# A change to a kernel

A Trainium2 kernel in Tile. Each change is traced through the code before it is run; then its result is given, and at the end why.

## The inputs

From the reference program:

~~~python
D_MODEL = 1024
BATCH = 1
SEQ = 256
DEPTH = 2
GRID_W = 64
CTX_LEN = 256
ATT_HEADS = 8
ATT_HEAD_DIM = 64
ATT_QK_DIM = ATT_HEADS * 2 * ATT_HEAD_DIM
ATT_V_DIM = ATT_HEADS * 2 * ATT_HEAD_DIM
Q_BLOCK = 128
ROPE_BASE = 10000.0
ROPE_PAIRS = ATT_HEAD_DIM // 4
SSD_D_INNER = 2 * D_MODEL
SSD_HEAD_DIM = 64
SSD_HEADS = SSD_D_INNER // SSD_HEAD_DIM
SSD_GROUPS = 8
SSD_STATE = 128
SSD_CONV = 5
SSD_CHUNK = 128
SSD_CONV_DIM = SSD_D_INNER + 2 * SSD_GROUPS * SSD_STATE
D_FF = 4 * D_MODEL
N_BRANCH = 2
N_MOD = 6
IN_DIM = 2 * ATT_QK_DIM + ATT_V_DIM + SSD_D_INNER + SSD_CONV_DIM + 2 * SSD_HEADS + N_BRANCH * D_MODEL
kernel_name = 'hybrid_diffattn_ssd_dit_trunk'
~~~

The reference program's inputs, by name, type and shape:

~~~text
x: float32 [1, 256, 1024]
c: float32 [1, 1024]
ctx: float32 [1, 256, 1024]
c_ctx: float32 [1024]
ada_w: float32 [2, 1024, 6144]
ada_b: float32 [2, 6144]
norm_mix_g: float32 [2, 1024]
w_in: float32 [2, 1024, 11328]
conv_w: float32 [2, 5, 4096]
conv_b: float32 [2, 4096]
dt_bias_f: float32 [2, 32]
dt_bias_b: float32 [2, 32]
a_log_f: float32 [2, 32]
a_log_b: float32 [2, 32]
ssd_d: float32 [2, 32]
ssd_norm_g: float32 [2, 2048]
lambda_q1: float32 [2, 64]
lambda_k1: float32 [2, 64]
lambda_q2: float32 [2, 64]
lambda_k2: float32 [2, 64]
attn_subln_g: float32 [2, 128]
w_attn_o: float32 [2, 1024, 1024]
w_ssd_o: float32 [2, 2048, 1024]
w_out: float32 [2, 1024, 1024]
norm_mlp_g: float32 [2, 1024]
w_mlp1: float32 [2, 1024, 4096]
w_mlp2: float32 [2, 4096, 1024]
final_norm_g: float32 [1024]
~~~

## The kernel

This version passes the check below. Parts that the changes do not touch are left out, as marked.

~~~python
import math
from contextlib import ExitStack
import numpy as np
import concourse.bass as bass
import concourse.tile as tile
from concourse import mybir
from concourse._compat import with_exitstack
F32 = mybir.dt.float32
F32R = mybir.dt.float32r
BF16 = mybir.dt.bfloat16
I32 = mybir.dt.int32
AF = mybir.ActivationFunctionType
ALU = mybir.AluOpType
AX = mybir.AxisListType
PSUM = bass.MemoryType.PSUM
DRAM = bass.MemoryType.DRAM
P = 128
D = 1024
KD = D // P
SEQ = 256
TOK = 512
NT = 4
DEPTH = 2
G = 8
HPG = 4
HD = 64
KF = 4
NV = 8 + 8 + 16 + 160 + 32 + 16 + 1 + 48
VB = 288
@with_exitstack
def trunk(ctx, tc, x_in, c_in, c_col, ada_w, wt, wb, pv, rows, consts, fin_g, out):
    nc = tc.nc
    V, A, PE, GP = nc.vector, nc.scalar, nc.tensor, nc.gpsimd
    pool = lambda name, bufs=1, **kw: ctx.enter_context(tc.tile_pool(name=name, bufs=bufs, **kw))
# ... lines 35 to 38 left out
    dp = pool("dp", space=DRAM)
    pp = pool("pp", bufs=3, space=PSUM)
    pm = pool("pm", bufs=5, space=PSUM)
    onecol = cp.tile([P, 1], F32, name="onecol")
    V.memset(onecol, 1.0)
    cact_d = dp.tile([P, 2, D], F32, name="cact_d")
    modcs = []
    for l in range(DEPTH):
        modcs.append(cp.tile([P, 48, 2], F32, name=f"modc{l}"))
    def S_tile(i, n=TOK):
        return sp.tile([P, n], F32, tag=f"S{i}", name=f"S{i}")
    def raw_tile(src, n):
        raw = wp.tile([P, n], F32, tag="raw", name="raw", bufs=3)
        nc.sync.dma_start(raw, src)
        return raw
    def load_w(src, n=D, split=False):
        raw = raw_tile(src, n)
        hi = wp.tile([P, n], F32R, tag="whi", name="whi", bufs=3)
        A.copy(hi, raw)
        lo = wp.tile([P, n], F32R, tag="wlo", name="wlo", bufs=3)
        m = n // 2 if split else n
        GP.tensor_sub(lo[:, :m], raw[:, :m], hi[:, :m].bitcast(F32))
        if split:
            V.tensor_sub(lo[:, m:], raw[:, m:], hi[:, m:].bitcast(F32))
        return hi, lo
    def mm3(ps, w, xs, cols, first=True, last=True):
        hi, lo = w
        c = slice(*cols)
        nk = len(xs)
        for k, (xh, xl) in enumerate(xs):
            ks = slice(k * P, (k + 1) * P)
            PE.matmul(ps[:, c], lhsT=hi[:, ks], rhs=xh[:, c], start=first and k == 0, stop=False)
            PE.matmul(ps[:, c], lhsT=hi[:, ks], rhs=xl[:, c], start=False, stop=False)
            PE.matmul(ps[:, c], lhsT=lo[:, ks], rhs=xh[:, c], start=False, stop=last and k == nk - 1)
    def rsqrt_small(pl, y, x, shp):
        t = pl.tile(shp, F32, tag="nwt", name="nwt", bufs=2)
        V.tensor_scalar(t.bitcast(I32), x.bitcast(I32), 1, None, op0=ALU.logical_shift_right)
        V.tensor_scalar(y.bitcast(I32), t.bitcast(I32), -1.0, float(0x5F3759DF), op0=ALU.mult, op1=ALU.add)
        V.tensor_scalar(x, x, -0.5, None, op0=ALU.mult)
        for _ in range(3):
            V.tensor_mul(t, y, y)
            V.tensor_mul(t, t, x)
            V.scalar_tensor_tensor(out=y, in0=t, scalar=1.5, in1=y, op0=ALU.add, op1=ALU.mult)
    def rstd_bc(pl, parts, T, scale, eps, table=False):
        nt = T // P
        pss = []
        for t in range(nt):
            pss.append(pm.tile([P, 1], F32, tag="m", name="ps_ss"))
        for i, a in enumerate(parts):
            for t in range(nt):
                PE.matmul(pss[t], lhsT=a[:, t * P:(t + 1) * P], rhs=onecol, start=i == 0, stop=i == len(parts) - 1)
        m = pl.tile([P, nt], F32, tag="nm", name="nm", bufs=2)
        y = pl.tile([P, nt], F32, tag="ny", name="ny", bufs=2)
        for t in range(nt):
            V.tensor_scalar(m[:, t:t + 1], pss[t], scale, eps, op0=ALU.mult, op1=ALU.add)
        if table:
            r = pl.tile([P, nt], F32, tag="nr", name="nr", bufs=2)
            A.activation(r, m, AF.Sqrt)
            V.tensor_scalar(m, m, -0.5, None, op0=ALU.mult)
            V.reciprocal(y, r)
            V.tensor_mul(r, y, y)
            V.tensor_mul(r, r, m)
            V.scalar_tensor_tensor(out=y, in0=r, scalar=1.5, in1=y, op0=ALU.add, op1=ALU.mult)
        else:
            rsqrt_small(pl, y, m, [P, nt])
        pb = pm.tile([P, T], F32, tag="m", name="ps_bc")
        for t in range(nt):
            PE.matmul(pb[:, t * P:(t + 1) * P], lhsT=y[:, t:t + 1].to_broadcast([P, P]), rhs=ident,
                      start=True, stop=True)
        return pb
    def sumsq(pl, accs, src, T, f):
        if f == 0:
            A.activation(accs, src, AF.Square)
            return [accs]
        sq = pl.tile([P, T], F32, tag="sq", name="sq", bufs=2)
        A.activation(sq, src, AF.Square)
        if f == KD - 1:
            return [accs, sq]
        V.tensor_add(accs, accs, sq)
        return [accs]
    def ada(pl, ca, l, tiles, streams, split=(), load=None):
        for f in tiles:
            raw = (load or raw_tile)(ada_w[l, f], D)
            for s in streams:
                jt = "jka" if f in split else "jkv"
                junk = pl.tile([P, D], BF16, tag=jt, name=jt)
                if f in split:
                    pr = pl.tile([P, D], F32, tag="prod", name="prod", bufs=3)
                    GP.tensor_mul(pr, raw, ca[:, s, :])
                    A.activation(junk, pr, AF.Copy, scale=0.5, accum_out=modcs[l][:, f, s:s + 1])
                else:
                    V.tensor_tensor_reduce(out=junk, in0=raw, in1=ca[:, s, :], scale=0.5, scalar=0.0,
                                           op0=ALU.mult, op1=ALU.add, accum_out=modcs[l][:, f, s:s + 1])
    def ada_bias(l, f0, f1, ns):
        V.tensor_tensor(modcs[l][:, f0:f1, 0:ns], modcs[l][:, f0:f1, 0:ns],
                        pvs[l][:, 241 + f0:241 + f1].unsqueeze(2).to_broadcast([P, f1 - f0, ns]), op=ALU.add)
    def h_tiles():
        hs = []
        for k in range(KD):
            hi = hp.tile([P, TOK], F32R, tag=f"hh{k}", name=f"hh{k}")
            lo = hp.tile([P, TOK], F32R, tag=f"hl{k}", name=f"hl{k}")
            hs.append((hi, lo))
        return hs
    def make_h(pl, hs, xs, rb, aff, bof, s, k):
        a, b = s * SEQ, s * SEQ + SEQ
        t = pl.tile([P, SEQ], F32, tag="ht", name="ht", bufs=3)
        V.tensor_mul(t, xs[k][:, a:b], rb)
        V.tensor_scalar(t, t, aff[:, k, s:s + 1], bof[:, k, s:s + 1], op0=ALU.mult, op1=ALU.add)
        hi, lo = hs[k]
        A.copy(hi[:, a:b], t)
        GP.tensor_sub(lo[:, a:b], t, hi[:, a:b].bitcast(F32))
    def affine(l, f0, g0, ns):
        a = npool.tile([P, KD, 2], F32, tag=f"aff{f0}{l}", name=f"aff{f0}{l}")
        V.scalar_tensor_tensor(out=a[:, :, 0:ns], in0=modcs[l][:, f0:f0 + 8, 0:ns], scalar=1.0,
                               in1=pvs[l][:, g0:g0 + 8].unsqueeze(2).to_broadcast([P, KD, ns]), op0=ALU.add, op1=ALU.mult)
        return a
    npool = ctx.enter_context(tc.tile_pool(name="np", bufs=1))
    cst = cp.tile([P, 8 * P + 544], F32, name="cst")
    ident, Um, Lm, SLm, SUm, ones = (cst[:, i * P:(i + 1) * P] for i in range(6))
    Uc, Lc = cst[:, 6 * P + 544:7 * P + 544], cst[:, 7 * P + 544:8 * P + 544]
    cos = cst[:, 6 * P:6 * P + 256]
    sin = cst[:, 6 * P + 256:6 * P + 512]
    ind = cst[:, 6 * P + 512:6 * P + 544]
    pvs = []
    for l in range(DEPTH):
        pvs.append(cp.tile([P, NV], F32, name=f"pv{l}"))
    fing = cp.tile([P, KD], F32, name="fing")
    def load_consts():
        nc.sync.dma_start(cst[:, P:], consts[:, P:])
        nc.sync.dma_start(pvs[1], pv[1])
        nc.sync.dma_start(fing, fin_g)
    def v_mm(psv, toks, k, hi, lo, r, n):
        xh, xl = hs[k]
        for t in toks:
            ts_ = slice(t * P, (t + 1) * P)
            ps = psv[t]
            PE.matmul(ps[:, :n], lhsT=xh[:, ts_], rhs=hi[:, r], start=k == 0, stop=False)
            PE.matmul(ps[:, :n], lhsT=xl[:, ts_], rhs=hi[:, r], start=False, stop=False)
            PE.matmul(ps[:, :n], lhsT=xh[:, ts_], rhs=lo[:, r], start=False, stop=k == KD - 1)
    def v_ps(t):
        return pm.tile([P, TOK], F32, tag="m", name="ps_v")
    t1 = ctx.enter_context(tc.tile_pool(name="t1", bufs=1))
    parts = []
    with tc.tile_pool(name="t0", bufs=1) as t0:
        cact = t0.tile([P, 2, D], F32, name="cact")
        orow = t0.tile([1, P], F32, name="orow")
        V.memset(orow, 1.0)
        crs = []
        for s in range(2):
            cr = t0.tile([1, D], F32, name=f"cr{s}")
            nc.sync.dma_start(cr, c_in[s:s + 1, :])
            crs.append(cr)
        ccol = t0.tile([P, KD, 2], F32, name="ccol")
        nc.sync.dma_start(ccol, c_col)
        def early_raw(l, f):
            raw = t0.tile([P, D], F32, tag="eraw", name="eraw", bufs=11)
            nc.sync.dma_start(raw, ada_w[l, f])
            return raw
        scl, sft, wvs = {}, {}, {}
        scl[0] = early_raw(0, 8)
        xs = []
        for k in range(KD):
            t = S_tile(k)
            nc.sync.dma_start(t, x_in[:, k, :])
            xs.append(t)
        nc.sync.dma_start(ident, consts[:, 0:P])
        nc.sync.dma_start(pvs[0], pv[0])
        for s in range(2):
            for h in range(2):
                hs_ = slice(h * 512, h * 512 + 512)
                pc = pp.tile([P, 512], F32, tag="pp", name="ps_c")
                PE.matmul(pc, lhsT=orow, rhs=crs[s][:, hs_], start=True, stop=True)
                ct = t0.tile([P, 512], F32, tag="ct", name="ct", bufs=2)
                A.activation(ct, pc, AF.Tanh, scale=0.5)
                V.scalar_tensor_tensor(out=cact[:, s, hs_], in0=ct, scalar=1.0, in1=pc, op0=ALU.add, op1=ALU.mult)
        cth = t0.tile([P, KD, 2], F32, name="cth")
        A.activation(cth, ccol, AF.Tanh, scale=0.5)
        V.tensor_scalar(ccol, ccol, 0.5, None, op0=ALU.mult)
        V.scalar_tensor_tensor(out=ccol, in0=cth, scalar=1.0, in1=ccol, op0=ALU.add, op1=ALU.mult)
        for k in range(KD):
            sq = t0.tile([P, TOK], F32, tag="sq", name="sq", bufs=8)
            A.activation(sq, xs[k], AF.Square)
            parts.append(sq)
        def ttr(k):
            for s in range(2):
                junk = t0.tile([P, D], BF16, tag="jkv", name="jkv")
                V.tensor_tensor_reduce(out=junk, in0=scl[k], in1=cact[:, s, :], scale=0.5, scalar=0.0,
                                       op0=ALU.mult, op1=ALU.add, accum_out=modcs[0][:, 8 + k, s:s + 1])
        ttr(0)
        rb = rstd_bc(t0, parts, TOK, 1.0 / D, 1e-6, table=True)
        rbs2 = [rb[:, 0:SEQ], rb[:, SEQ:TOK]]
        ng0, ab0 = pvs[0][:, 0:8], pvs[0][:, 241:257]
        gb = t0.tile([P, KD], F32, name="gb")
        V.scalar_tensor_tensor(out=gb, in0=ab0[:, 8:16], scalar=1.0, in1=ng0, op0=ALU.add, op1=ALU.mult)
        aff1 = npool.tile([P, KD, 2], F32, name="aff0")
        hs = h_tiles()
        def loads(k):
            sft[k] = early_raw(0, k)
            if k:
                scl[k] = early_raw(0, 8 + k)
            w = t0.tile([P, 512], F32, tag="wraw", name="wraw", bufs=8)
            nc.sync.dma_start(w, wb[0, :, k * 512:(k + 1) * 512])
            wvs[k] = w
        def shift(k):
            ps = pp.tile([P, 2], F32, tag="pp", name="ps_ad")
            for q in range(KD):
                PE.matmul(ps, lhsT=sft[k][:, q * P:(q + 1) * P], rhs=ccol[:, q, :], start=q == 0, stop=q == KD - 1)
            V.tensor_scalar(modcs[0][:, k, :], ps, ab0[:, k:k + 1], None, op0=ALU.add)
        for k in range(KD):
            loads(k)
        load_consts()
        nc.sync.dma_start(cact_d, cact)
        v0 = [v_ps(t) for t in range(NT)]
        shift(0)
        for k in range(KD):
            if k:
                ttr(k)
            V.tensor_scalar(aff1[:, k, :], modcs[0][:, 8 + k, :], ng0[:, k:k + 1], gb[:, k:k + 1], op0=ALU.mult, op1=ALU.add)
            for s in range(2):
                make_h(t1, hs, xs, rbs2[s], aff1, modcs[0][:, 0:8, :], s, k)
            hi = wp.tile([P, 512], F32R, tag="whi", name="whi", bufs=3)
            A.copy(hi, wvs[k])
            lo = wp.tile([P, 512], F32R, tag="wlo", name="wlo", bufs=3)
            GP.tensor_sub(lo, wvs[k], hi.bitcast(F32))
            if k + 1 < KD:
                shift(k + 1)
            v_mm(v0, range(NT), k, hi, lo, slice(0, 512), 512)
    x_spill = [x_in[:, k, :] for k in range(KD)]
    for l in range(DEPTH):
        full = l < DEPTH - 1
        T = TOK if full else SEQ
# ... lines 270 to 272 left out
        widx = [0]
        def next_w(split=False):
            i = widx[0]
            widx[0] += 1
            return load_w(wt[l, i], split=split)
        lay = ExitStack()
        lp = lay.enter_context(tc.tile_pool(name=f"lp{l}", bufs=1))
        pvl = pvs[l]
        nmg, nlg, sng = pvl[:, 0:8], pvl[:, 8:16], pvl[:, 16:32]
        cw, cb, dch, subg = pvl[:, 32:192], pvl[:, 192:224], pvl[:, 224:240], pvl[:, 240:241]
        modc = modcs[l]
        def h_ctx():
            for k in range(KD):
                make_h(t1, hs, xs, rbs2[1], aff1, modc[:, 0:8, :], 1, k)
        if l:
            x_spill = []
            for k in range(KD):
                d = dp.tile([P, T], F32, tag=f"xd{k}", name=f"xd{k}")
                nc.sync.dma_start(d, xs[k][:, :T])
                x_spill.append(d)
        ph = ExitStack()
        wk = ph.enter_context(tc.tile_pool(name=f"wk{l}", bufs=1))
        def tmp(tag="th", bufs=2, n=TOK):
            return wk.tile([P, n], F32, tag=tag, name=tag, bufs=bufs)
        rowt = tmp("es", 4)[:, 0:384]
        nc.sync.dma_start(rowt, rows[l])
        lamp = tmp("es", 4)[:, 0:128].rearrange("p (a c) -> p a c", a=2)
        rl = rowt[:, 128:384].rearrange("p (a b c) -> p a b c", a=2, b=2)
        V.tensor_mul(lamp, rl[:, :, 0, :], rl[:, :, 1, :])
        lams = wk.tile([P, 2], F32, name="lams")
        V.tensor_reduce(lams, lamp, axis=AX.X, op=ALU.add)
        A.activation(lams, lams, AF.Exp)
        neglam = wk.tile([P, 1], F32, name="neglam")
        V.scalar_tensor_tensor(out=neglam, in0=lams[:, 1:2], scalar=-lam_init, in1=lams[:, 0:1],
                               op0=ALU.add, op1=ALU.subtract)
        subs = wk.tile([P, 1], F32, name="subs")
        V.tensor_scalar(subs, subg, 1.0 - lam_init, None, op0=ALU.mult)
        u = tmp("rw", 1)[:, :NT * 64].rearrange("p (t h) -> p t h", t=NT)
        vt = [[None, None] for _ in range(NT)]
        def vtile(t, half):
            vt[t][half] = S_tile(2 * t + half)
            return vt[t][half]
        def v_half0(toks_):
            v0 = {t: v_ps(t) for t in toks_}
            for k in range(0, KD, 2):
                hi, lo = load_w(wb[l, :, k * 512:(k + 2) * 512], split=True)
                for i in range(2):
                    v_mm(v0, toks_, k + i, hi, lo, slice(i * 512, i * 512 + 512), 512)
            for t in toks_:
                A.copy(vtile(t, 0), v0[t])
        if l == 0:
            for t in range(NT):
                A.copy(vtile(t, 0), v0[t])
        else:
            v_half0((0, 1))
            h_ctx()
            v_half0((2, 3))
        for j in range(2):
            psv = {t: (pm if t % 2 else pp).tile([P, TOK], F32, tag="m" if t % 2 else "pp", name="ps_v") for t in range(NT)}
            for a, b in ((0, 3), (3, 6), (6, 8)):
                o = KD * 512 + j * KD * VB + a * VB
                hi, lo = load_w(wb[l, :, o:o + (b - a) * VB], n=(b - a) * VB, split=True)
                for k in range(a, b):
                    v_mm(psv, range(NT), k, hi, lo, slice((k - a) * VB, (k - a + 1) * VB), VB)
# ... lines 337 to 343 left out
        def t256(tag, bufs):
            return tmp(tag, bufs)[:, :NT * 64].rearrange("p (t h) -> p t h", t=NT)
# ... lines 346 to 348 left out
        V.scalar_tensor_tensor(out=e, in0=u, scalar=-1.0, in1=u, op0=ALU.mult, op1=ALU.max)
        A.activation(e, e, AF.Exp, scale=-1.0)
        V.tensor_scalar(s2, e, 2.0, None, op0=ALU.add)
# ... lines 352 to 358 left out
        V.tensor_scalar(u, u, 0.0, None, op0=ALU.max)
        V.tensor_scalar(e, e, 2.0, None, op0=ALU.mult)
        V.tensor_mul(dt, dt, e)
        V.tensor_add(dt, dt, u)
        ea = wk.tile([P, 64], F32, name="ea")
# ... lines 364 to 367 left out
        ecs = wk.tile([P, NT, 64], F32, name="ecs")
        wst = wk.tile([P, NT, 64], F32, name="wst")
        cdec = wk.tile([P, NT, 64], F32, name="cdec")
        for dst, mf, mb in ((ecs, Um, Lm), (wst, SLm, SUm), (cdec, ones, ones)):
            ps = pm.tile([P, NT, 64], F32, tag="m", name="ps_cs")
# ... lines 373 to 376 left out
        for d in range(2):
            ps = pm.tile([P, NT, P], F32, tag="m", name="ps_ct")
# ... lines 379 to 383 left out
            csr = wk.tile([P, NT, P], F32R, name=f"csr{d}")
# ... lines 385 to 387 left out
            lt = wk.tile([P, NT, P], F32R, name=f"lt{d}")
# ... lines 389 to 397 left out
        V.tensor_scalar(ecs, ecs, 0.5, None, op0=ALU.mult)
        dt4 = wk.tile([P, NT, 64], F32, name="dt4")
        V.tensor_scalar(dt4, dt, 0.25, None, op0=ALU.mult)
        dch5 = wk.tile([P, 16], F32, name="dch5")
        V.tensor_scalar(dch5, dch, 0.5, None, op0=ALU.mult)
        sng5 = lp.tile([P, 16], F32, name="sng5")
        V.tensor_scalar(sng5, sng, 0.5, None, op0=ALU.mult)
        ssacc = npool.tile([P, TOK], F32, tag="acc", name="ssacc")[:, :T]
        yz_d, att_d = [], []
        def proj(n, split=False, name="ps_p"):
            w = next_w(split)
            ps = pp.tile([P, TOK], F32, tag="pp", name=name)
            mm3(ps, w, hs, (0, n))
            return ps
        def conv_silu(ps, wi, n, tag, bufs):
            ns = n // SEQ
            a = wk.tile([P, TOK], F32, tag=tag, name=tag, bufs=bufs)
# ... lines 415 to 427 left out
        def mixer(g, x2, b2, c2, qts):
            half, hc = g // 4, (g % 4) * P
            s0a = wk.tile([P, 4], F32, tag="s0a", name="s0a", bufs=2)
            ssa = wk.tile([P, 4], F32, tag="ssa", name="ssa", bufs=2)
            osb = wk.tile([P, 4, P], F32, tag="osb", name="osb", bufs=1)
# ... lines 433 to 435 left out
            def span(t):
                return (0, TOK) if t < 2 else (SEQ, SEQ)
            def scores(t):
                koff, nk = span(t)
                es = []
                mx = wk.tile([P, 4], F32, tag="mx", name="mx", bufs=4)
                for c in range(2):
                    ps = pm.tile([P, TOK], F32, tag="m", name="ps_sc")
# ... lines 444 to 460 left out
            def atr(t):
                koff, nk = span(t)
                pt = pm.tile([P, TOK], F32, tag="m", name="ps_at")
                for kt in range(nk // P):
                    PE.transpose(pt[:, kt * P:(kt + 1) * P], ets[t][:, kt * P:(kt + 1) * P], ident)
                aT = tmp("aT", 2)
                A.copy(aT[:, :nk], pt[:, :nk])
                ats[t] = aT
            def pvm(t):
                koff, nk = span(t)
                po = pm.tile([P, P], F32, tag="m", name="ps_o")
                for kt in range(nk // P):
                    PE.matmul(po, lhsT=ats[t][:, kt * P:(kt + 1) * P], rhs=vt[kt + koff // P][half][:, hc:hc + P],
                              start=kt == 0, stop=kt == nk // P - 1)
                A.activation(osb[:, t, :], po, AF.Square, accum_out=ssa[:, t:t + 1])
                A.copy(osb[:, t, :], po)
            def onorm():
                n = slice(0, ntq)
                y = wk.tile([P, 4], F32, tag="ya", name="ya", bufs=2)
                V.scalar_tensor_tensor(out=s0a[:, n], in0=s0a[:, n], scalar=1e-6, in1=s0a[:, n], op0=ALU.mult, op1=ALU.mult)
                V.scalar_tensor_tensor(out=s0a[:, n], in0=ssa[:, n], scalar=1.0 / P, in1=s0a[:, n], op0=ALU.mult, op1=ALU.add)
                rsqrt_small(wk, y[:, n], s0a[:, n], [P, ntq])
                for t in tq:
                    A.activation(osb[:, t, :], osb[:, t, :], AF.Copy, scale=y[:, t:t + 1])
            def oT():
                pt = pm.tile([P, TOK], F32, tag="m", name="ps_oT")
                for t in tq:
                    PE.transpose(pt[:, t * P:(t + 1) * P], osb[:, t, :], ident)
                if g % 2 == 0:
                    att_d.append(dp.tile([P, 2, T], F32, tag=f"att{g // 2}", name=f"att{g // 2}"))
                ao = tmp("yz", 1)
                A.activation(ao[:, :T], pt[:, :T], AF.Copy, scale=subs)
                nc.sync.dma_start(att_d[g // 2][:, g % 2, :], ao[:, :T])
            xtok = wk.tile([P, NT, 2 * P], F32, tag="xtok", name="xtok")
            btok = wk.tile([P, NT, P], F32, tag="btok", name="btok")
# ... lines 496 to 498 left out
            ysb = wk.tile([P, ntq, HPG, HD], F32, tag="ysb", name="ysb")
            y1 = wk.tile([P, 2, T], F32, tag="y1", name="y1")
            def toks():
                for i in range(2):
                    pt = pm.tile([P, NT, P], F32, tag="m", name="ps_xt")
                    for t in range(NT):
                        PE.transpose(pt[:, t, :], x2[i][:, t * P:(t + 1) * P], ident)
                    A.mul(xtok[:, :, i * P:(i + 1) * P], pt, 0.5)
                pt = pm.tile([P, NT, P], F32, tag="m", name="ps_bt")
                for t in range(NT):
                    PE.transpose(pt[:, t, :], b2[:, t * P:(t + 1) * P], ident)
                A.mul(btok, pt, 0.5)
            def xdec(t, d):
                xd = wk.tile([P, HPG, HD], F32, tag="xd", name="xd", bufs=2)
                V.tensor_tensor(xd, xtok[:, t, :].rearrange("p (h e) -> p h e", h=HPG),
                                wst[:, t, hf if d == 0 else hb].unsqueeze(2).to_broadcast([P, HPG, HD]), op=ALU.mult)
                xds[t, d] = xd
            def state(t, d, nxt):
                ps = pm.tile([P, HPG, HD], F32, tag="m", name="ps_st")
                PE.matmul(ps, lhsT=btok[:, t, :], rhs=xds[t, d], start=True, stop=True)
                hh = hf if d == 0 else hb
                if nxt not in Hs:
                    Hs[nxt] = wk.tile([P, 2, HPG, HD] if nxt < 2 else [P, HPG, HD], F32, tag=f"H{nxt}", name=f"H{nxt}")
                H = Hv(nxt, d)
                if t == (2, 3)[d]:
                    A.copy(H, ps)
                else:
                    V.tensor_tensor(H, Hv(t, d), cdec[:, t, hh].unsqueeze(2).to_broadcast([P, HPG, HD]), op=ALU.mult)
                    V.tensor_add(H, H, ps)
            def Hv(t, d):
                return Hs[t][:, d] if t < 2 else Hs[t]
            def rbuild(t):
                for d in range(2):
                    R = wk.tile([P, HPG, P], F32R, tag="R", name="R", bufs=4)
                    for h in range(HPG):
                        GP.tensor_scalar(R[:, h, :], csrs[d][:, t, :].bitcast(F32), ind[:, 4 * g + h:4 * g + h + 1], 1.0,
                                         op0=ALU.mult, op1=ALU.mult)
                    Rs.setdefault(t, []).append(R)
            def cbm(t):
                tk = slice(t * P, (t + 1) * P)
                pcb = pm.tile([P, P], F32, tag="m", name="ps_cb")
                PE.matmul(pcb, lhsT=b2[:, tk], rhs=c2[:, tk], start=True, stop=True)
                cbu = wk.tile([P, P], F32, tag="cbu", name="cbu", bufs=2)
                V.tensor_mul(cbu, pcb, Um)
                cbl = wk.tile([P, P], F32, tag="cbl", name="cbl", bufs=2)
                V.tensor_mul(cbl, pcb, Lm)
                M = wk.tile([P, HPG, P], F32, tag="M", name="M", bufs=2)
# ... lines 546 to 550 left out
            def seg(t):
                E = wk.tile([P, HPG, P], F32, tag="E", name="E", bufs=1)
                pss = []
                for d in range(2):
                    pse = pm.tile([P, HPG, P], F32, tag="m", name="ps_sg")
                    PE.matmul(pse, lhsT=lts[d][:, t, :], rhs=Rs[t][d], start=True, stop=True)
                    pss.append(pse)
                A.copy(E, pss[0])
                V.tensor_tensor(E, E, pss[1], op=ALU.min)
                A.activation(E, E, AF.Exp)
                V.tensor_mul(Ms[t], Ms[t], E)
            def ych(t):
                tk = slice(t * P, (t + 1) * P)
                M = Ms[t]
                py = pm.tile([P, 2, P], F32, tag="m", name="ps_y")
# ... lines 566 to 570 left out
                pz = pm.tile([P, 2, HPG, HD], F32, tag="m", name="ps_z")
# ... lines 572 to 584 left out
            def yout():
                yd = dp.tile([P, 2, T], F32, tag=f"yz{g}", name=f"yz{g}")
                for i in range(2):
                    pt = pm.tile([P, TOK], F32, tag="m", name="ps_yT")
# ... lines 589 to 625 left out
        def step():
            for gen in list(live):
                if next(gen, 0) == 0:
                    live.remove(gen)
        def rope(raw, qk):
# ... lines 631 to 636 left out
            q0 = wk.tile([P, 2, TOK], F32R, tag="q0", name="q0")
            q1 = wk.tile([P, 2, TOK], F32R, tag="q1", name="q1")
            kl = wk.tile([P, TOK], F32R, tag="kl", name="kl")
# ... lines 640 to 648 left out
        def zproj(g):
            z2s[g] = []
            for i in range(2):
                step()
                ps = proj(T)
                t = tmp()
                A.activation(t[:, :T], ps[:, :T], AF.Tanh, scale=0.5)
                z = wk.tile([P, T], F32, tag=f"z2{i}", name=f"z2{i}")
                V.scalar_tensor_tensor(out=z, in0=t[:, :T], scalar=1.0, in1=ps[:, :T], op0=ALU.add, op1=ALU.mult)
                z2s[g].append(z)
        for g in range(G):
# ... lines 660 to 668 left out
            qk = wk.tile([P, 2, TOK], F32, tag="qk", name="qk", bufs=1)
# ... lines 670 to 692 left out
        hpool = late.enter_context(tc.tile_pool(name=f"hpool{l}", bufs=1))
        todo = []
        if full:
            lt_pool = late.enter_context(tc.tile_pool(name="late", bufs=1))
            cact = lt_pool.tile([P, 2, D], F32, name="cact2")
# ... lines 698 to 700 left out
        def late_raw(src, n):
            raw = lt_pool.tile([P, n], F32, tag="araw", name="araw", bufs=2)
            nc.sync.dma_start(raw, src)
            return raw
        def more_ada(n=1):
            for _ in range(min(n, len(todo))):
                al, f, st = todo.pop(0)
                ada(lt_pool, cact, al, (f,), st, load=late_raw)
        gp = ExitStack()
        gpool = gp.enter_context(tc.tile_pool(name=f"gp{l}", bufs=2))
        yp = gp.enter_context(tc.tile_pool(name=f"yp{l}", bufs=1))
        def pair_split(r, dst, scale):
            for i in range(2):
                rv = r[:, i * T:(i + 1) * T]
                if scale is not None:
                    V.tensor_scalar(rv, rv, scale[:, i:i + 1], None, op0=ALU.mult)
                hi, lo = dst(i)
                A.copy(hi, rv)
                (V if i == 0 else GP).tensor_sub(lo, rv, hi.bitcast(F32))
                yield hi, lo
        def big(tag, k):
            hi = yp.tile([P, T], F32R, tag=f"{tag}h{k}", name=f"{tag}h{k}")
            lo = yp.tile([P, T], F32R, tag=f"{tag}l{k}", name=f"{tag}l{k}")
            return hi, lo
        tgs, att, yzs = [], [], []
        for f in range(KD):
            ps = proj(T, not full)
            t = yp.tile([P, T], F32, name=f"gs{f}")
# ... lines 729 to 734 left out
        def yz_load(j):
            r = raw_tile(yz_d[j].rearrange("p a t -> p (a t)"), 2 * T)
            return pair_split(r, lambda i: big("B" if j < 4 else "A", (2 * j + i) % 8), sng5[:, 2 * j:2 * j + 2])
        for f in range(KD):
            w = next_w(not full)
            pa = pp.tile([P, TOK], F32, tag="pp", name="ps_ao")
# ... lines 741 to 750 left out
        for q in range(2):
            for f in range(KD):
                pa = pp.tile([P, TOK], F32, tag="pp", name="ps_so")
                mm3(pa, next_w(not full), yzs[8 * q:8 * q + 8], (0, T))
                t = gpool.tile([P, T], F32, tag="gt", name="gt")
# ... lines 756 to 771 left out
        mod2h = lp.tile([P, KD, ns], F32, name="mod2h")
# ... lines 773 to 775 left out
        xs = []
# ... lines 777 to 780 left out
        hs = h_tiles()
        w0 = widx[0]
        def resid(pl, s, gate, xs_in, tag, ss, after=None):
            a, b = s * SEQ, s * SEQ + SEQ
            acc = pl.tile([P, SEQ], F32, tag=f"ac{s}", name=f"ac{s}")
            parts = None
            for f in range(KD):
                w = next_w(True)
                ps = pp.tile([P, TOK], F32, tag="pp", name=tag)
# ... lines 790 to 805 left out
        mp = ml.enter_context(tc.tile_pool(name=f"mp{l}", bufs=1))
        for q in range(KF):
            rs = []
            pss = {}
            nsplit = 3 if q == 0 and full else 0
            w0 = widx[0]
            for j in range(nsplit):
                pss[j] = pp.tile([P, TOK], F32, tag="pp", name="ps_h")
                mm3(pss[j], next_w(True), hs, (0, SEQ))
                for k in ((), (0, 1, 2, 3), (4, 5, 6, 7))[j]:
                    make_h(t1, hs, xs, rb2[1], aff2, modc[:, 24:32, :], 1, k)
            widx[0] = w0
            for j in range(8):
                if j < nsplit:
                    ps = pss[j]
                    mm3(ps, next_w(True), hs, (SEQ, TOK))
                else:
                    ps = proj(T, not full)
                r = mp.tile([P, T], F32, tag="r", name="r", bufs=3)
                V.tensor_scalar(r, ps[:, :T], 0.0, None, op0=ALU.max)
                V.tensor_mul(r, r, ps[:, :T])
                hi = mp.tile([P, TOK], F32R, tag=f"rh{j}", name=f"rh{j}", bufs=2)
                lo = mp.tile([P, TOK], F32R, tag=f"rl{j}", name=f"rl{j}", bufs=2)
                A.copy(hi[:, :T], r)
                V.tensor_sub(lo[:, :T], r, hi[:, :T].bitcast(F32))
                rs.append((hi, lo))
                if (3 <= j if q == 0 else j < 7):
                    more_ada()
            if q < KF - 1:
                for f in range(KD):
                    w = next_w(not full)
                    ps = pp.tile([P, TOK], F32, tag="pp", name="ps_m2")
                    mm3(ps, w, rs, (0, T))
                    for s, a, b in segs:
                        V.scalar_tensor_tensor(out=xs[f][:, a:b], in0=ps[:, a:b], scalar=modc[:, 40 + f, s:s + 1],
                                               in1=xs[f][:, a:b], op0=ALU.mult, op1=ALU.add)
                    more_ada()
            else:
                if full:
                    ada_bias(1, 0, 16, 2)
                    ada_bias(1, 16, 48, 1)
                    aff1 = affine(1, 8, 0, 2)
                    hs = h_tiles()
                w0 = widx[0]
                rbs2 = []
                for s in range(ns):
                    widx[0] = w0
                    rbs2.append(resid(hpool, s, modc[:, 40:48, :], rs, "ps_m2", False,
                                      (lambda k: make_h(t1, hs, xs, rbs2[0], aff1, modcs[1][:, 0:8, :], 0, k)) if s else None))
        ml.close()
        late.close()
        if not full:
            for f in range(KD):
                V.tensor_mul(xs[f], xs[f], rbs2[0])
                A.activation(xs[f], xs[f], AF.Copy, scale=fing[:, f:f + 1])
                nc.sync.dma_start(out[:, f, :], xs[f])
        lay.close()
def _tiles(w):
    kt, n = w.shape[0] // P, w.shape[1] // P
    return w.reshape(kt, P, n, P).transpose(2, 1, 0, 3)
def _layout(inp):
    f = lambda a: np.ascontiguousarray(np.asarray(a))
    inp = {k: np.asarray(v) for k, v in inp.items()}
    cols = lambda a: a.reshape(-1, P).T
    arr = {}
    xc = np.concatenate([inp["x"][0], inp["ctx"][0]], 0)
    arr["x_in"] = f(xc.T.reshape(KD, P, TOK).transpose(1, 0, 2))
    arr["c_in"] = f(np.stack([inp["c"][0], inp["c_ctx"]]))
    arr["c_col"] = f(np.stack([inp["c"][0], inp["c_ctx"]]).reshape(2, KD, P).transpose(2, 1, 0))
    aw = f(inp["ada_w"].transpose(0, 2, 1).reshape(DEPTH, 48, P, D))
    aw[0, 0:8] = _tiles(inp["ada_w"][0][:, 0:D]).reshape(KD, P, D)
    arr["ada_w"] = aw
    wts, wbs, pvs, rws = [], [], [], []
    for l in range(DEPTH):
        wi = inp["w_in"][l]
        sec = lambda o, n: _tiles(wi[:, o:o + n])
        q, k, z = sec(0, 1024), sec(1024, 1024), sec(3072, 2048)
        x, b, c = sec(5120, 2048), sec(7168, 1024), sec(8192, 1024)
        ga, gs = sec(9280, 1024), sec(10304, 1024)
        ao = _tiles(inp["w_attn_o"][l])
        so = _tiles(inp["w_ssd_o"][l]).reshape(8, P, 2, 8, P).transpose(0, 2, 1, 3, 4)
        wo = _tiles(inp["w_out"][l])
        m1 = _tiles(inp["w_mlp1"][l])
        m2 = _tiles(inp["w_mlp2"][l]).reshape(8, P, KF, 8, P).transpose(2, 0, 1, 3, 4)
        t = []
        for g in range(G):
# ... lines 892 to 897 left out
        for i in range(KF):
            t += list(m1[8 * i:8 * i + 8]) + list(m2[i])
        wts.append(np.stack(t).reshape(len(t), P, D))
        v = wi[:, 2048:3072]
        dv = np.concatenate([wi[:, 9216:9280], v[:, 512:]], 1)
        wbs.append(np.concatenate([v[:, :512].reshape(KD, P, 512).transpose(1, 0, 2).reshape(P, KD * 512),
                                   dv.reshape(KD, P, 2, VB).transpose(1, 2, 0, 3).reshape(P, 2 * KD * VB)], 1))
        cw = inp["conv_w"][l].T.reshape(32, P, 5).transpose(1, 0, 2).reshape(P, 160)
        pvs.append(np.concatenate([
            cols(inp["norm_mix_g"][l]), cols(inp["norm_mlp_g"][l]), cols(inp["ssd_norm_g"][l]), cw,
            cols(inp["conv_b"][l]), cols(np.repeat(inp["ssd_d"][l], HD)), cols(inp["attn_subln_g"][l]),
            cols(inp["ada_b"][l])], 1))
        rw = np.concatenate([inp["dt_bias_f"][l], inp["dt_bias_b"][l], inp["a_log_f"][l], inp["a_log_b"][l],
                             inp["lambda_q1"][l], inp["lambda_k1"][l], inp["lambda_q2"][l], inp["lambda_k2"][l]])
        rws.append(np.broadcast_to(rw, (P, 384)))
    arr["wt"], arr["wb"], arr["pv"], arr["rows"] = f(np.stack(wts)), f(np.stack(wbs)), f(np.stack(pvs)), f(np.stack(rws))
    i = np.arange(P)
    r, cidx = i[:, None], i[None, :]
    masks = [r == cidx, r <= cidx, r >= cidx, r > cidx, r < cidx, r >= 0 * cidx]
    tok = np.arange(SEQ)
    inv = np.float32(10000.0) ** (-np.arange(16, dtype=np.float32) / 16)
    ang = np.concatenate([(tok // 64).astype(np.float32)[:, None] * inv, (tok % 64).astype(np.float32)[:, None] * inv], 1)
    cs, sn = np.cos(ang).T, np.sin(ang).T
    arr["consts"] = f(np.concatenate([m.astype(np.float32) for m in masks]
                                     + [np.tile(cs, (4, 1)), np.concatenate([-sn, sn, -sn, sn], 0), np.tile(np.eye(32), (4, 1))]
                                     + [masks[1] * 1.0 - (r < HD), masks[2] * 1.0 - (r >= HD)], 1).astype(np.float32))
    arr["fin_g"] = f(cols(inp["final_norm_g"]))
    return arr
_ORDER = ["x_in", "c_in", "c_col", "ada_w", "wt", "wb", "pv", "rows", "consts", "fin_g"]
def kernel(**inputs):
    import concourse.bacc as bacc
    from concourse.bass_utils import run_bass_kernel_spmd
    arr = _layout(inputs)
    nc = bacc.Bacc("TRN2", target_bir_lowering=False, num_devices=1)
    args = [nc.dram_tensor(n, arr[n].shape, mybir.dt.from_np(arr[n].dtype), kind="ExternalInput").ap() for n in _ORDER]
    out = nc.dram_tensor("out", (P, KD, SEQ), F32, kind="ExternalOutput").ap()
    with tile.TileContext(nc) as tc:
        trunk(tc, *args, out)
    r = run_bass_kernel_spmd(nc, [arr], core_ids=[0])
    o = r.results[0]["out"]
    return np.ascontiguousarray(o.transpose(1, 0, 2).reshape(D, SEQ).T)[None]
~~~

## The check

Each version is built for the chip and then run in the instruction-level simulator with its race detector on. The run must end, and the outputs must be finite and agree with the reference within bounds. A version can fail by a data race, a semaphore race, a deadlock, NaN or inf, wrong values, a read of memory that it has not written, or a refusal by the build. The simulator fills memory that was never written with NaN and refuses most reads of bytes that still belong to an earlier tile. Tile gives a tile its slot at its first write; tiles of one tag take their slots in the order in which the code first writes them, while other ready work may be reordered; a deadlock over slots is found when the kernel is built.

## Change 1, to the kernel above

~~~diff
--- before.py
+++ after.py
@@ -27,6 +27,11 @@
 KF = 4
 NV = 8 + 8 + 16 + 160 + 32 + 16 + 1 + 48
 VB = 288
+EARLY = (0, 1, 2, 8, "c", 3, 5, "x", "x", 6, 9, -1, 10, -2, 7, 11, -3, 4, -4, 12, -5, 13, -6, 14, -7, 15, -8)
+POOLF = ((7, 0), (7, 1))
+HDVE = ((6, 1), (7, 0), (7, 1))
+LATER = (((9, 1), (10, 0), (10, 1)), ((11, 0), (11, 1), (4, 0), (7, 0)), ((4, 1), (12, 0), (-6, 0), (-6, 1), (7, 1)),
+         ((-7, 0), (12, 1), (13, 0), (13, 1)), ((-7, 1), (14, 0), (14, 1)), ((15, 0), (15, 1)), (), ())
 @with_exitstack
 def trunk(ctx, tc, x_in, c_in, c_col, ada_w, wt, wb, pv, rows, consts, fin_g, out):
     nc = tc.nc
@@ -79,7 +84,8 @@
             V.tensor_mul(t, y, y)
             V.tensor_mul(t, t, x)
             V.scalar_tensor_tensor(out=y, in0=t, scalar=1.5, in1=y, op0=ALU.add, op1=ALU.mult)
-    def rstd_bc(pl, parts, T, scale, eps, table=False):
+    last_y = [None]
+    def rstd_bc(pl, parts, T, scale, eps, table=False, mid=None):
         nt = T // P
         pss = []
         for t in range(nt):
@@ -87,6 +93,8 @@
         for i, a in enumerate(parts):
             for t in range(nt):
                 PE.matmul(pss[t], lhsT=a[:, t * P:(t + 1) * P], rhs=onecol, start=i == 0, stop=i == len(parts) - 1)
+        if mid:
+            mid()
         m = pl.tile([P, nt], F32, tag="nm", name="nm", bufs=2)
         y = pl.tile([P, nt], F32, tag="ny", name="ny", bufs=2)
         for t in range(nt):
@@ -98,7 +106,7 @@
             V.reciprocal(y, r)
             V.tensor_mul(r, y, y)
             V.tensor_mul(r, r, m)
-            V.scalar_tensor_tensor(out=y, in0=r, scalar=1.5, in1=y, op0=ALU.add, op1=ALU.mult)
+            last_y[0] = V.scalar_tensor_tensor(out=y, in0=r, scalar=1.5, in1=y, op0=ALU.add, op1=ALU.mult)
         else:
             rsqrt_small(pl, y, m, [P, nt])
         pb = pm.tile([P, T], F32, tag="m", name="ps_bc")
@@ -139,14 +147,20 @@
             lo = hp.tile([P, TOK], F32R, tag=f"hl{k}", name=f"hl{k}")
             hs.append((hi, lo))
         return hs
+    def norm_h(hs, xs, rb, sc, bi, s, k, dve=False):
+        a, b = s * SEQ, s * SEQ + SEQ
+        hi, lo = hs[k]
+        t = t1.tile([P, SEQ], F32, tag="ht", name="ht", bufs=3)
+        V.scalar_tensor_tensor(out=t, in0=xs[k][:, a:b], scalar=sc, in1=rb, op0=ALU.mult, op1=ALU.mult)
+        if dve:
+            A.activation(hi[:, a:b], t, AF.Identity, bias=bi)
+            V.scalar_tensor_tensor(out=lo[:, a:b], in0=t, scalar=bi, in1=hi[:, a:b].bitcast(F32), op0=ALU.add, op1=ALU.subtract)
+        else:
+            A.activation(t, t, AF.Identity, bias=bi)
+            A.copy(hi[:, a:b], t)
+            GP.tensor_sub(lo[:, a:b], t, hi[:, a:b].bitcast(F32))
     def make_h(pl, hs, xs, rb, aff, bof, s, k):
-        a, b = s * SEQ, s * SEQ + SEQ
-        t = pl.tile([P, SEQ], F32, tag="ht", name="ht", bufs=3)
-        V.tensor_mul(t, xs[k][:, a:b], rb)
-        V.tensor_scalar(t, t, aff[:, k, s:s + 1], bof[:, k, s:s + 1], op0=ALU.mult, op1=ALU.add)
-        hi, lo = hs[k]
-        A.copy(hi[:, a:b], t)
-        GP.tensor_sub(lo[:, a:b], t, hi[:, a:b].bitcast(F32))
+        norm_h(hs, xs, rb, aff[:, k, s:s + 1], bof[:, k, s:s + 1], s, k)
     def affine(l, f0, g0, ns):
         a = npool.tile([P, KD, 2], F32, tag=f"aff{f0}{l}", name=f"aff{f0}{l}")
         V.scalar_tensor_tensor(out=a[:, :, 0:ns], in0=modcs[l][:, f0:f0 + 8, 0:ns], scalar=1.0,
@@ -178,7 +192,7 @@
     def v_ps(t):
         return pm.tile([P, TOK], F32, tag="m", name="ps_v")
     t1 = ctx.enter_context(tc.tile_pool(name="t1", bufs=1))
-    parts = []
+    first = len(nc.cur_bb.bb.instructions)
     with tc.tile_pool(name="t0", bufs=1) as t0:
         cact = t0.tile([P, 2, D], F32, name="cact")
         orow = t0.tile([1, P], F32, name="orow")
@@ -190,79 +204,144 @@
             crs.append(cr)
         ccol = t0.tile([P, KD, 2], F32, name="ccol")
         nc.sync.dma_start(ccol, c_col)
-        def early_raw(l, f):
-            raw = t0.tile([P, D], F32, tag="eraw", name="eraw", bufs=11)
-            nc.sync.dma_start(raw, ada_w[l, f])
-            return raw
-        scl, sft, wvs = {}, {}, {}
-        scl[0] = early_raw(0, 8)
+        aws, wvs = {}, {}
+        def early(f):
+            aws[f] = t0.tile([P, D], F32, tag="eraw", name="eraw", bufs=10)
+            nc.sync.dma_start(aws[f], ada_w[0, f])
+        def early_w(k):
+            wvs[k] = t0.tile([P, 512], F32, tag="wraw", name="wraw", bufs=6)
+            nc.sync.dma_start(wvs[k], wb[0, :, k * 512:(k + 1) * 512])
         xs = []
-        for k in range(KD):
-            t = S_tile(k)
-            nc.sync.dma_start(t, x_in[:, k, :])
-            xs.append(t)
-        nc.sync.dma_start(ident, consts[:, 0:P])
-        nc.sync.dma_start(pvs[0], pv[0])
+        for i in EARLY:
+            if i == "x":
+                for k in range(len(xs), len(xs) + 4):
+                    t = S_tile(k)
+                    nc.sync.dma_start(t, x_in[:, k, :])
+                    xs.append(t)
+            elif i == "c":
+                nc.sync.dma_start(ident, consts[:, 0:P])
+                nc.sync.dma_start(pvs[0], pv[0])
+            elif i < 0:
+                early_w(-1 - i)
+            else:
+                early(i)
+        ro = t0.tile([1, P], F32R, name="ro")
+        A.copy(ro, orow)
+        cth = t0.tile([P, KD, 2], F32, name="cth")
+        pcs = []
         for s in range(2):
             for h in range(2):
                 hs_ = slice(h * 512, h * 512 + 512)
-                pc = pp.tile([P, 512], F32, tag="pp", name="ps_c")
-                PE.matmul(pc, lhsT=orow, rhs=crs[s][:, hs_], start=True, stop=True)
-                ct = t0.tile([P, 512], F32, tag="ct", name="ct", bufs=2)
-                A.activation(ct, pc, AF.Tanh, scale=0.5)
-                V.scalar_tensor_tensor(out=cact[:, s, hs_], in0=ct, scalar=1.0, in1=pc, op0=ALU.add, op1=ALU.mult)
-        cth = t0.tile([P, KD, 2], F32, name="cth")
-        A.activation(cth, ccol, AF.Tanh, scale=0.5)
-        V.tensor_scalar(ccol, ccol, 0.5, None, op0=ALU.mult)
-        V.scalar_tensor_tensor(out=ccol, in0=cth, scalar=1.0, in1=ccol, op0=ALU.add, op1=ALU.mult)
-        for k in range(KD):
-            sq = t0.tile([P, TOK], F32, tag="sq", name="sq", bufs=8)
-            A.activation(sq, xs[k], AF.Square)
-            parts.append(sq)
-        def ttr(k):
-            for s in range(2):
-                junk = t0.tile([P, D], BF16, tag="jkv", name="jkv")
-                V.tensor_tensor_reduce(out=junk, in0=scl[k], in1=cact[:, s, :], scale=0.5, scalar=0.0,
-                                       op0=ALU.mult, op1=ALU.add, accum_out=modcs[0][:, 8 + k, s:s + 1])
-        ttr(0)
-        rb = rstd_bc(t0, parts, TOK, 1.0 / D, 1e-6, table=True)
-        rbs2 = [rb[:, 0:SEQ], rb[:, SEQ:TOK]]
+                ch = t0.tile([1, 512], F32R, tag="ch", name="ch", bufs=2)
+                A.copy(ch, crs[s][:, hs_])
+                cl = t0.tile([1, 512], F32R, tag="cl", name="cl", bufs=2)
+                V.tensor_sub(cl, crs[s][:, hs_], ch.bitcast(F32))
+                pc = pm.tile([P, 512], F32, tag="m", name="ps_c")
+                PE.matmul(pc, lhsT=ro, rhs=ch, start=True, stop=False)
+                PE.matmul(pc, lhsT=ro, rhs=cl, start=False, stop=True)
+                pcs.append((s, hs_, pc))
+                if s == 0 and h == 1:
+                    A.activation(cth, ccol, AF.Tanh, scale=0.5)
+                    V.tensor_scalar(ccol, ccol, 0.5, None, op0=ALU.mult)
+                    V.scalar_tensor_tensor(out=ccol, in0=cth, scalar=1.0, in1=ccol, op0=ALU.add, op1=ALU.mult)
+        def cact_bc(i):
+            s, hs_, pc = pcs[i]
+            ct = t0.tile([P, 512], F32, tag="ct", name="ct", bufs=2)
+            A.activation(ct, pc, AF.Tanh, scale=0.5)
+            V.scalar_tensor_tensor(out=cact[:, s, hs_], in0=ct, scalar=1.0, in1=pc, op0=ALU.add, op1=ALU.mult)
+        am, prods = {}, {}
+        def am_tile(f):
+            if f not in am:
+                am[f] = t0.tile([P, 2], F32, name=f"am{f}")
+            return am[f]
+        def ttr(f, s):
+            junk = t0.tile([P, D], BF16, tag="jkv", name="jkv")
+            V.tensor_tensor_reduce(out=junk, in0=aws[f], in1=cact[:, s, :], scale=0.5, scalar=0.0,
+                                   op0=ALU.mult, op1=ALU.add, accum_out=am_tile(f)[:, s:s + 1])
+        def prod(f, s):
+            prods[f, s] = t0.tile([P, D], F32, tag="prod", name="prod", bufs=3)
+            GP.tensor_mul(prods[f, s], aws[f], cact[:, s, :])
+        def pacc(f, s):
+            junk = t0.tile([P, D], BF16, tag="jka", name="jka")
+            A.activation(junk, prods[f, s], AF.Copy, scale=0.5, accum_out=am_tile(f)[:, s:s + 1])
+        def fix(f):
+            m = am[f]
+            if f < KD:
+                V.tensor_scalar(m, m, ab0[:, f:f + 1], None, op0=ALU.add)
+            else:
+                V.tensor_scalar(m, m, ng0[:, f - KD:f - KD + 1], gb[:, f - KD:f - KD + 1], op0=ALU.mult, op1=ALU.add)
+        pa = pp.tile([2, 512], F32, tag="pp", name="ps_ad")
+        def shifts(q0, q1):
+            for q in range(q0, q1):
+                PE.matmul(pa, lhsT=ccol[:, q, :], rhs=aws[q // 2][:, (q % 2) * 512:(q % 2) * 512 + 512],
+                          start=q == 0, stop=q == KD - 1)
+        acc = t0.tile([P, TOK], F32, name="acc0")
+        def square(k):
+            if k == 0:
+                A.activation(acc, xs[0], AF.Square)
+            else:
+                sq = t0.tile([P, TOK], F32, tag="sq", name="sq", bufs=3)
+                A.activation(sq, xs[k], AF.Square)
+                V.tensor_add(acc, acc, sq)
+        cact_bc(0)
+        cact_bc(1)
+        cact_bc(2)
+        cact_bc(3)
+        shifts(0, KD)
+        ttr(8, 0)
+        prod(5, 0)
+        ttr(8, 1)
+        prod(5, 1)
+        for k in range(4):
+            square(k)
+        sh = t0.tile([2, 512], F32, name="sh")
+        A.copy(sh, pa)
         ng0, ab0 = pvs[0][:, 0:8], pvs[0][:, 241:257]
         gb = t0.tile([P, KD], F32, name="gb")
         V.scalar_tensor_tensor(out=gb, in0=ab0[:, 8:16], scalar=1.0, in1=ng0, op0=ALU.add, op1=ALU.mult)
-        aff1 = npool.tile([P, KD, 2], F32, name="aff0")
+        fix(8)
+        for k in range(4, KD):
+            square(k)
+        for f in range(4):
+            pt = pm.tile([P, 2], F32, tag="m", name="ps_at")
+            PE.transpose(pt, sh[:, f * P:(f + 1) * P], ident[0:2, 0:2])
+            V.tensor_scalar(am_tile(f), pt, ab0[:, f:f + 1], None, op0=ALU.add)
+        rb = rstd_bc(t0, [acc], TOK, 1.0 / D, 1e-6, table=True)
+        rbs2 = [rb[:, 0:SEQ], rb[:, SEQ:TOK]]
+        pacc(5, 0)
+        pacc(5, 1)
+        prod(6, 0)
+        prod(6, 1)
+        ttr(9, 0)
+        fix(5)
         hs = h_tiles()
-        def loads(k):
-            sft[k] = early_raw(0, k)
-            if k:
-                scl[k] = early_raw(0, 8 + k)
-            w = t0.tile([P, 512], F32, tag="wraw", name="wraw", bufs=8)
-            nc.sync.dma_start(w, wb[0, :, k * 512:(k + 1) * 512])
-            wvs[k] = w
-        def shift(k):
-            ps = pp.tile([P, 2], F32, tag="pp", name="ps_ad")
-            for q in range(KD):
-                PE.matmul(ps, lhsT=sft[k][:, q * P:(q + 1) * P], rhs=ccol[:, q, :], start=q == 0, stop=q == KD - 1)
-            V.tensor_scalar(modcs[0][:, k, :], ps, ab0[:, k:k + 1], None, op0=ALU.add)
+        v0 = [v_ps(t) for t in range(NT)]
         for k in range(KD):
-            loads(k)
-        load_consts()
-        nc.sync.dma_start(cact_d, cact)
-        v0 = [v_ps(t) for t in range(NT)]
-        shift(0)
-        for k in range(KD):
-            if k:
-                ttr(k)
-            V.tensor_scalar(aff1[:, k, :], modcs[0][:, 8 + k, :], ng0[:, k:k + 1], gb[:, k:k + 1], op0=ALU.mult, op1=ALU.add)
-            for s in range(2):
-                make_h(t1, hs, xs, rbs2[s], aff1, modcs[0][:, 0:8, :], s, k)
             hi = wp.tile([P, 512], F32R, tag="whi", name="whi", bufs=3)
             A.copy(hi, wvs[k])
             lo = wp.tile([P, 512], F32R, tag="wlo", name="wlo", bufs=3)
             GP.tensor_sub(lo, wvs[k], hi.bitcast(F32))
-            if k + 1 < KD:
-                shift(k + 1)
+            for s in range(2):
+                norm_h(hs, xs, rbs2[s], am[8 + k][:, s:s + 1], am[k][:, s:s + 1], s, k, dve=(k, s) in HDVE)
             v_mm(v0, range(NT), k, hi, lo, slice(0, 512), 512)
+            for f, s in LATER[k]:
+                if f < 0:
+                    pacc(-f, s)
+                elif (f, s) in POOLF:
+                    prod(f, s)
+                else:
+                    ttr(f, s)
+                if s == 1 and (f < 0 or (f, s) not in POOLF):
+                    fix(abs(f))
+        startup = nc.cur_bb.bb.instructions[first:]
+        load_consts()
+        nc.sync.dma_start(cact_d, cact)
+    prev = {}
+    for i in startup:
+        if i.engine in prev:
+            tc.add_manual_dep(i, prev[i.engine], mybir.DependencyInfo(mybir.DependencyClass.NoSync, mybir.DependencyReason.DATA),
+                              reason="order")
+        prev[i.engine] = i.name
     x_spill = [x_in[:, k, :] for k in range(KD)]
     for l in range(DEPTH):
         full = l < DEPTH - 1
@@ -873,7 +952,7 @@
     arr["c_in"] = f(np.stack([inp["c"][0], inp["c_ctx"]]))
     arr["c_col"] = f(np.stack([inp["c"][0], inp["c_ctx"]]).reshape(2, KD, P).transpose(2, 1, 0))
     aw = f(inp["ada_w"].transpose(0, 2, 1).reshape(DEPTH, 48, P, D))
-    aw[0, 0:8] = _tiles(inp["ada_w"][0][:, 0:D]).reshape(KD, P, D)
+    aw[0, 0:4] = inp["ada_w"][0][:, 0:512].reshape(4, 2, P, 512).transpose(0, 2, 1, 3).reshape(4, P, D)
     arr["ada_w"] = aw
     wts, wbs, pvs, rws = [], [], [], []
     for l in range(DEPTH):
~~~

### Trace

1. The hunks in order.
 - Constants: `EARLY`, `POOLF`, `HDVE`, `LATER`.
 - `rstd_bc`: gains `mid` (never passed) and records `last_y` (never read).
 - `norm_h`: replaces the body of `make_h`, tag `ht` in `t1`, writes halves of `hs[k]`.
 - Startup loads: `eraw` 11 to 10 slots, `wraw` 8 to 6, order from `EARLY`.
 - c broadcast: F32R tiles `ro`, `ch`, `cl`; four `pc` tiles move to PSUM tag `m`.
 - Modulation: small `am{f}` tiles replace `modcs[0][:, 0:16]` and `aff0`; `prod` and `jka` are added; shifts 0 to 3 go through `pa` [2,512] and transposes.
 - Squares are summed into `acc0`.
 - A per-engine chain of NoSync edges covers `startup`.
 - `_layout`: `aw[0, 0:4]` gets a new layout.

2. Does the new layout match the matmul? `reshape(4, 2, P, 512).transpose(0, 2, 1, 3)` puts W[j*256+i*128+p, c] at tile j, partition p, column i*512+c. `shifts` reads `aws[q // 2][:, (q % 2) * 512:...]`, so q=0 is rows 0-127, q=5 is tile 2 upper half, rows 640-767, and q=7 is rows 896-1023. `ccol[:, q, :]` holds c[q*128+p]. `pa` is then [2,512]: one bank, one group, start at q=0 and stop at q=7. Transposing `sh[:, f*P:(f+1)*P]` against `ident[0:2, 0:2]` gives [128,2], and `ab0[:, f:f+1]` is added. Tiles 4 to 7 keep the transposed layout that `ttr` and `prod` expect. The numbers agree.

3. Scales. `cact` is (tanh(c/2)+1)*c and every reduction has `scale=0.5`, giving silu. `cth` reads `ccol` before it is halved. `fix` for f>=8 gives m*ng + (1+ab)*ng; for f<8 it gives m+ab. Both equal the removed formulas. The c broadcast as `ch` plus `cl` against ones keeps the remainder of the rounding, so it stays close to fp32.

4. Is every `am` finished before its trip? k=0: am0 from the transpose, am8 by `fix(8)`. k=1: `ttr(9, 0)` before the loop, (9,1) and its fix in `LATER[0]`. k=2: 10 in `LATER[0]`. k=3: 11 in `LATER[1]`. k=4: 12 has s=0 in `LATER[2]` and s=1 in `LATER[3]`; 4 in `LATER[1]` and `LATER[2]`. k=5: 13 in `LATER[3]`; 5 by the two `pacc` calls and `fix(5)`. k=6: 14 in `LATER[4]`, 6 by the two -6 entries of `LATER[2]`. k=7: 15 in `LATER[5]`; 7 by -7 in `LATER[3]` and `LATER[4]`. The entry (7,1) only produces, and the `POOLF` test keeps `fix(7)` from running there. Each fix happens once, after both columns.

5. Can the forced order make the `eraw` slots a cycle? Writes go 0,1,2,8,3,5,6,9,10,7, then 11,4,12,13,14,15. The six reuses need six releases: 0 to 3 end with `shifts`, 8 with `ttr(8, 1)`, 5 with `prod(5, 1)`. Those need only cr, ccol and these early tiles, all earlier on the sync queue. No later load is required.

6. `wraw`: weights 0 to 5 fill six slots. Weight 6 waits for weight 0's two readers in trip 0, and tile 15 is issued behind it. Trip 0 uses am0, am8, xs and rb, never 15. Weight 7 waits for weight 1's readers in trip 1, which need tile 9, loaded long before. Tile 15 is first wanted in `LATER[5]`. No loop.

7. `prod`, three slots: (5,0),(5,1),(6,0), then (6,1) waits for `pacc(5, 0)`, which stands ahead on ScalarE and waits on nothing from GpSimd beyond `prod(5, 0)`. (7,0) takes the slot freed by `pacc(5, 1)`. (7,1) needs `pacc(6, 0)`, listed before it in `LATER[2]`. `ch`, `cl`, `ct` and `sq` are read by instructions that precede their reuse on every chain. `ht` in three slots is released by the lo subtraction of the same half.

8. PSUM: `pp` 3 plus `pm` 5 is eight banks. Tag `m` is written as pc x4, pt x4, ps_ss x4, ps_bc, ps_v x4. The four pc tiles are held until `cact_bc`; the first transpose can take the fifth slot and the rest follow those reads. ps_ss plus ps_bc is five. rb plus four ps_v is five again, after VectorE has read ps_ss. Each open group has its own bank, so the `first_mm` clearing of the Trainium skill's PSUM page does not cross groups.

9. Operands. `norm_h` has in0 in SBUF and only `rb` in PSUM, so the one-PSUM-input rule of the Trainium skill's PSUM page holds. GpSimd reads `aws`, `cact`, `t` and `hi`, all SBUF. Two-input VectorE operations start at partition 0. In the `HDVE` form, hi is rounded t+bi and lo is (t+bi)-hi; the pair is consistent.

10. Space in `t0`, bytes per partition: cact 8192, cr 8192, eraw 40960, wraw 12288, ch, cl and ct 12288, prod 12288, sq 6144, acc0, sh, jkv and jka 8192, orow and ro 1024, am 512, small tiles about 352. Sum 110432. Outside: wp 36864, S 16384, hh/hl 32768 at one buffer, cp 9472, t1 3072, np about 2240; sum 100800. Together 211232 against about 208 KiB. It fits by about 1.6 KiB if the left-out pool lines use one buffer and hide no larger tile. The margin is thin but positive.

11. Are the dropped `modcs[0][:, 0:16]` and the old `aff1` read later? `h_ctx` runs only when l is 1, with `modcs[1]`, after `aff1 = affine(1, 8, 0, 2)`. Printed layer-0 readers use columns 24:32 and 40:48. The lines building `todo` and layer 0's bias are left out. The old columns 8:16 held no bias, but `gb` already carried it into the old `aff1`, so a later bias add over them would have had no purpose.

12. The chain. `startup` is cut before `load_consts`, each `i` gets an edge to the previous instruction of its engine, and data dependencies also point backward in the program, so the edges agree with them. NoSync edges only order one queue; semaphores for data still come from the ordinary tracking. The argument order matches one where the later instruction comes first and the earlier one's name second. `load_consts` and the `cact_d` store stay free; they touch `cst[:, P:]`, apart from `ident`, and read finished `cact`.

13. Weighing: values, coverage, slots and banks close. The riskiest new access is the chained load of `wvs[6]` ahead of tile 15, closed by trip 0 using only `am[8]` and `am[0]`. What remains is the thin SBUF margin and unseen readers of the dropped columns. The forecast is a pass.

Verdict before the run: it passes the check (chance of passing: 83 in 100).

### Result

The version passed the check.

## Why change 1 passed

A near version read memory that it had not written, or went out of bounds:

~~~text
RuntimeError: Attempt to read data for sbuf tensor am13_508 (id: 151) accessed memory that's uninitialized
~~~

From that version to this one:

~~~diff
--- before.py
+++ after.py
@@ -29,8 +29,8 @@
 VB = 288
 EARLY = (0, 1, 2, 8, "c", 3, 5, "x", "x", 6, 9, -1, 10, -2, 7, 11, -3, 4, -4, 12, -5, 13, -6, 14, -7, 15, -8)
-POOLF = ((6, 0), (6, 1), (7, 0), (7, 1), (13, 1), (15, 1))
-HDVE = ()
-LATER = (((6, 0), (9, 1), (10, 0), (10, 1)), ((6, 1), (11, 0), (11, 1)), ((-6, 0), (7, 0), (4, 0), (4, 1)),
-         ((-6, 1), (7, 1), (12, 0), (12, 1)), ((-7, 0), (13, 1), (13, 0)), ((-7, 1), (-13, 1), (14, 0), (14, 1)), ((15, 0), (15, 1), (-15, 1)), ())
+POOLF = ((7, 0), (7, 1))
+HDVE = ((6, 1), (7, 0), (7, 1))
+LATER = (((9, 1), (10, 0), (10, 1)), ((11, 0), (11, 1), (4, 0), (7, 0)), ((4, 1), (12, 0), (-6, 0), (-6, 1), (7, 1)),
+         ((-7, 0), (12, 1), (13, 0), (13, 1)), ((-7, 1), (14, 0), (14, 1)), ((15, 0), (15, 1)), (), ())
 @with_exitstack
 def trunk(ctx, tc, x_in, c_in, c_col, ada_w, wt, wb, pv, rows, consts, fin_g, out):
@@ -311,4 +311,6 @@
         pacc(5, 0)
         pacc(5, 1)
+        prod(6, 0)
+        prod(6, 1)
         ttr(9, 0)
         fix(5)
~~~

Layer 0's modulation values are completed partly inside its loop. Trip k reads `am[8 + k][:, s:s + 1]` and `am[k][:, s:s + 1]` in `norm_h`, and the entries of `LATER[k]` run only after those reads. Each tile must therefore be complete before the loop or in an earlier trip. The tightest cases finished inside the loop sit one trip ahead: 9 and 12.

For tile 13 the line is `((-7, 0), (12, 1), (13, 0), (13, 1))`, which is `LATER[3]`. Both `ttr` calls and `fix(13)` come two trips before trip 5 reads it.

The near version had `(13, 1)` in `POOLF`, so `LATER[4]` issued only `prod(13, 1)`. The `pacc` that writes column 1 was `(-13, 1)` in `LATER[5]`, after trip 5's `norm_h` calls. The read of `am[13][:, 1:2]` as `sc` is therefore ahead of that column's first write, and the message names `am13_508` as uninitialized. That the reader is this `norm_h` is likely; the message names only the tensor. Column 0 had been written but not yet fixed, so it would also have been the wrong scale.

The rule that a read needs an earlier write comes from the check and the message; the order comes from the code.

On a chip. No chip run of this version is shown, and a pass in the simulator leaves that open.

The trace in hindsight. The forecast was right. Step 4 decided it: it counts each `am` tile against the trip that reads it and puts 13 in `LATER[3]`, which is exactly where the near version failed. The counts hold again: six `eraw` reuses against six releases, five `m` banks at most, and 110432 plus 100800 giving 211232 bytes against about 212,800, about 1,600 to spare. Step 10 rested on left-out pool lines, step 11 on left-out readers of the dropped `modcs[0]` columns plus a guess about a purposeless bias add, and step 12 on a guess about the argument order of `add_manual_dep`. The pass settles, for the check, that space suffices, that the build finds no cycle, and that no left-out reader meets unwritten columns.

To carry over. When a table drives which work runs after each loop trip, list for every tile the trip whose entry makes its last write and fix, and require it to be earlier than the trip that reads the tile. Where a product and its accumulation are separate entries, count the accumulation as the write.
